# Weight-chunk splitting: low halves formed by an accumulating DMA, with the loads, counts and waits around it

A Trainium2 kernel in raw Bass, reviewed for correctness before it was run.

## The reference

~~~python
import math
import jax, jax.numpy as jnp
from jax import lax
import numpy as np
D_MODEL = 1024
BATCH = 1
SEQ = 512
DEPTH = 1
DEC_BATCH = 8
DEC_SEQ = 16
PAST_LEN = 512
CHUNK = 64
D_CONV = 1024
CONV_W = 3
N_RET_HEADS = 4
RET_DK = 256
RET_DV = 512
D_RET_QK = N_RET_HEADS * RET_DK
D_RET_V = N_RET_HEADS * RET_DV
D_FF = 2816
ROPE_BASE = 10000.0
LN_EPS = 1e-5
GN_EPS = 1e-6
ALPHA = (2 * DEPTH) ** 0.25
BETA = (8 * DEPTH) ** -0.25
SPLITS = (D_CONV, D_CONV, D_CONV, D_RET_QK, D_RET_QK, D_RET_V, D_RET_V, D_MODEL, D_MODEL)
D_IN = sum(SPLITS)
kernel_name = "hybrid_shortconv_retention_macaron_deepnorm_step"
def layer_norm(x, g, b):
    xf = x.astype(jnp.float32)
    mu = xf.mean(-1, keepdims=True)
    var = jnp.square(xf - mu).mean(-1, keepdims=True)
    return ((xf - mu) * lax.rsqrt(var + LN_EPS)).astype(x.dtype) * g + b
def swiglu(x, w_up, w_down):
    a, b = jnp.split(x @ w_up, 2, axis=-1)
    return (jax.nn.silu(a) * b) @ w_down
def rotary(x, pos):
    half = x.shape[-1] // 2
    inv_freq = ROPE_BASE ** (-jnp.arange(half, dtype=jnp.float32) / half)
    ang = pos[:, None] * inv_freq[None, :]
    cos = jnp.cos(ang)[None, :, None, :].astype(x.dtype)
    sin = jnp.sin(ang)[None, :, None, :].astype(x.dtype)
    x1, x2 = x[..., :half], x[..., half:]
    return jnp.concatenate([x1 * cos - x2 * sin, x1 * sin + x2 * cos], axis=-1)
def retention_log_gamma():
    return jnp.log(1.0 - 2.0 ** (-5.0 - jnp.arange(N_RET_HEADS, dtype=jnp.float32)))
def retention_block(q, k, v, S, lg):
    L = q.shape[1]
    idx = jnp.arange(L, dtype=jnp.float32)
    diff = idx[:, None] - idx[None, :]
    decay = jnp.where(diff[None] >= 0,
                      jnp.exp(lg[:, None, None] * jnp.maximum(diff, 0.0)[None]), 0.0)
    scores = jnp.einsum('blhd,bmhd->bhlm', q, k) * decay[None]
    intra = jnp.einsum('bhlm,bmhe->blhe', scores, v)
    cross_dec = jnp.exp(lg[None, :] * (idx[:, None] + 1.0))
    cross = jnp.einsum('blhd,bhde->blhe', q, S) * cross_dec[None, :, :, None]
    k_dec = k * jnp.exp(lg[None, :] * (L - 1.0 - idx[:, None]))[None, :, :, None]
    S_new = jnp.exp(lg * L)[None, :, None, None] * S + jnp.einsum('blhd,blhe->bhde', k_dec, v)
    return intra + cross, S_new
def retention_seq(q, k, v, S0):
    lg = retention_log_gamma()
    B, T, H, _ = q.shape
    if T <= CHUNK:
        return retention_block(q, k, v, S0, lg)
    n = T // CHUNK
    def to_chunks(a):
        return a.reshape(B, n, CHUNK, H, a.shape[-1]).swapaxes(0, 1)
    def step(S, qkv):
        qc, kc, vc = qkv
        o, S = retention_block(qc, kc, vc, S, lg)
        return S, o
    S_fin, o = lax.scan(step, S0, (to_chunks(q), to_chunks(k), to_chunks(v)))
    o = o.swapaxes(0, 1).reshape(B, T, H, o.shape[-1])
    return o, S_fin
def short_conv(u, buf, w):
    T = u.shape[1]
    ext = jnp.concatenate([buf.astype(u.dtype), u], axis=1)
    y = sum(ext[:, j:j + T] * w[j] for j in range(CONV_W))
    return y, ext[:, -(CONV_W - 1):]
def mixer(x, pos, conv_buf, S0, w_in, conv_w, w_conv_br, w_ret_br, w_out):
    B, T, _ = x.shape
    offsets = np.cumsum(SPLITS)[:-1].tolist()
    cb, cc, ch, q, k, v, g, gc, gr = jnp.split(x @ w_in, offsets, axis=-1)
    yc, new_buf = short_conv(cc * ch, conv_buf, conv_w)
    y_conv = (cb * yc) @ w_conv_br
    qh = rotary(q.reshape(B, T, N_RET_HEADS, RET_DK), pos).astype(jnp.float32)
    kh = (rotary(k.reshape(B, T, N_RET_HEADS, RET_DK), pos) * (RET_DK ** -0.5)).astype(jnp.float32)
    vh = v.reshape(B, T, N_RET_HEADS, RET_DV).astype(jnp.float32)
    o, S_new = retention_seq(qh, kh, vh, S0.astype(jnp.float32))
    mu = o.mean(-1, keepdims=True)
    var = jnp.square(o - mu).mean(-1, keepdims=True)
    o = ((o - mu) * lax.rsqrt(var + GN_EPS)).astype(x.dtype).reshape(B, T, D_RET_V)
    y_ret = (o * jax.nn.silu(g)) @ w_ret_br
    m = jax.nn.sigmoid(gc) * y_conv + jax.nn.sigmoid(gr) * y_ret
    return m @ w_out, new_buf, S_new.astype(x.dtype)
def layer(x, pos, conv_buf, S0, ln1_g, ln1_b, ffn1_w_up, ffn1_w_down, w_in, conv_w, w_conv_br,
          w_ret_br, w_out, ln2_g, ln2_b, ffn2_w_up, ffn2_w_down, ln3_g, ln3_b):
    x = layer_norm(ALPHA * x + 0.5 * swiglu(x, ffn1_w_up, ffn1_w_down), ln1_g, ln1_b)
    h, new_buf, S_new = mixer(x, pos, conv_buf, S0, w_in, conv_w, w_conv_br, w_ret_br, w_out)
    x = layer_norm(ALPHA * x + h, ln2_g, ln2_b)
    x = layer_norm(ALPHA * x + 0.5 * swiglu(x, ffn2_w_up, ffn2_w_down), ln3_g, ln3_b)
    return x, new_buf, S_new
def setup_inputs(seed: int = 0) -> dict:
    key = jax.random.key(seed)
    ks = jax.random.split(key, 24)
    f32 = jnp.float32
    def nrm(k, shape, scale):
        return jax.random.normal(k, shape, f32) * scale
    def gain(k):
        return 1.0 + nrm(k, (DEPTH, D_MODEL), 0.02)
    def bias(k):
        return nrm(k, (DEPTH, D_MODEL), 0.02)
    col_scale = jnp.concatenate([
        jnp.full((n,), BETA if i in (2, 5) else 1.0, f32) for i, n in enumerate(SPLITS)])
    return {
        "x_prompt": nrm(ks[0], (BATCH, SEQ, D_MODEL), 1.0),
        "x_sample": nrm(ks[1], (DEC_BATCH, DEC_SEQ, D_MODEL), 1.0),
        "cache_conv": nrm(ks[2], (DEPTH, DEC_BATCH, CONV_W - 1, D_CONV), 1.0),
        "state_ret": nrm(ks[3], (DEPTH, DEC_BATCH, N_RET_HEADS, RET_DK, RET_DV), 1.0),
        "ln1_g": gain(ks[4]),
        "ln1_b": bias(ks[5]),
        "ffn1_w_up": nrm(ks[6], (DEPTH, D_MODEL, 2 * D_FF), D_MODEL ** -0.5),
        "ffn1_w_down": nrm(ks[7], (DEPTH, D_FF, D_MODEL), BETA * D_FF ** -0.5),
        "w_in": nrm(ks[8], (DEPTH, D_MODEL, D_IN), D_MODEL ** -0.5) * col_scale,
        "conv_w": nrm(ks[9], (DEPTH, CONV_W, D_CONV), CONV_W ** -0.5),
        "w_conv_br": nrm(ks[10], (DEPTH, D_CONV, D_MODEL), BETA * D_CONV ** -0.5),
        "w_ret_br": nrm(ks[11], (DEPTH, D_RET_V, D_MODEL), BETA * D_RET_V ** -0.5),
        "w_out": nrm(ks[12], (DEPTH, D_MODEL, D_MODEL), BETA * D_MODEL ** -0.5),
        "ln2_g": gain(ks[13]),
        "ln2_b": bias(ks[14]),
        "ffn2_w_up": nrm(ks[15], (DEPTH, D_MODEL, 2 * D_FF), D_MODEL ** -0.5),
        "ffn2_w_down": nrm(ks[16], (DEPTH, D_FF, D_MODEL), BETA * D_FF ** -0.5),
        "ln3_g": gain(ks[17]),
        "ln3_b": bias(ks[18]),
    }
def reference(x_prompt, x_sample, cache_conv, state_ret, ln1_g, ln1_b, ffn1_w_up, ffn1_w_down,
              w_in, conv_w, w_conv_br, w_ret_br, w_out, ln2_g, ln2_b, ffn2_w_up, ffn2_w_down,
              ln3_g, ln3_b):
    Bp, Tp, _ = x_prompt.shape
    Ts = x_sample.shape[1]
    pos_p = jnp.arange(Tp, dtype=jnp.float32)
    pos_s = PAST_LEN + jnp.arange(Ts, dtype=jnp.float32)
    yp, ys = x_prompt, x_sample
    conv_p, ret_p, conv_s, ret_s = [], [], [], []
    for l in range(DEPTH):
        params = (ln1_g[l], ln1_b[l], ffn1_w_up[l], ffn1_w_down[l], w_in[l], conv_w[l],
                  w_conv_br[l], w_ret_br[l], w_out[l], ln2_g[l], ln2_b[l], ffn2_w_up[l],
                  ffn2_w_down[l], ln3_g[l], ln3_b[l])
        buf0 = jnp.zeros((Bp, CONV_W - 1, D_CONV), x_prompt.dtype)
        S0 = jnp.zeros((Bp, N_RET_HEADS, RET_DK, RET_DV), jnp.float32)
        yp, cbp, sp = layer(yp, pos_p, buf0, S0, *params)
        ys, cbs, ss = layer(ys, pos_s, cache_conv[l], state_ret[l], *params)
        conv_p.append(cbp)
        ret_p.append(sp)
        conv_s.append(cbs)
        ret_s.append(ss)
    conv_prompt = jnp.stack(conv_p)
    ret_prompt = jnp.stack(ret_p)
    conv_sample = jnp.stack(conv_s)
    ret_sample = jnp.stack(ret_s)
    return (yp, ys, conv_prompt, ret_prompt, conv_sample, ret_sample)
_drawn_inputs = setup_inputs
def setup_inputs(seed=0):
    import zlib
    import numpy as np
    out = dict(_drawn_inputs(seed))
    spreads = {}
    factors = {'ln2_g': 2.717, 'ln2_b': 2.836, 'ln3_g': 2.875, 'ln3_b': 2.903}
    for name, (base, spread) in spreads.items():
        noise = np.random.default_rng([zlib.crc32(name.encode()), seed]).standard_normal(out[name].shape)
        drawn = base * np.exp(spread * noise) if base else spread * noise
        out[name] = __import__('jax').numpy.asarray(drawn.astype(out[name].dtype))
    for name, factor in factors.items():
        out[name] = (out[name] * factor).astype(out[name].dtype)
    return out
~~~

## The kernel before

This version passed the check below.

Parts that the change does not touch are left out, as marked.

~~~python
from contextlib import ExitStack
import concourse.bass as bass
import numpy as np
from concourse import mybir
D = 1024
NP, NS_, TS = 512, 8, 16
NT = NP + NS_ * TS
TT = NT // 128
PT = NP // 128
HALF = NT // 2
KT = D // 128
D_FF = 2816
FT = D_FF // 128
PAIRS = 10
GROUPS = (2, 4, 4, 4, 4, 4)
H, DK, DV = 4, 256, 512
PAST_LEN = 512
ALPHA = 2.0 ** 0.25
LN_EPS, GN_EPS = 1e-5, 1e-6
ROPE_BASE = 10000.0
EARLY = 3
FIRST_UNITS = 4
FIRST_HI = 4
IDLE_START = 16
LEVEL = 512
ADDED = 2
LEAD = 1
X_PIECES = [(half, range(k, k + 2)) for half in range(2) for k in range(0, KT, 2)]
NSPL = 3
FIRST_PARTS = [(0, (u,)) for u in range(4)] + [(j, us) for j in range(1, KT // 2) for us in ((0, 1, 2), (3,))]
FIRST_LOADS = [(0, 0, 2), (0, 2, 4)] + [(j, 0, 4) for j in range(1, KT // 2)]
FFN_CHUNKS = 4 + FT
QUADS = 2 * PAIRS
NQRAW = 2
HEAD_CHUNKS = 9
SWISH_TILES = 3
GATE_UNITS = 6
CHUNKS = 2 * FFN_CHUNKS + GATE_UNITS + KT + H * HEAD_CHUNKS + KT
HEAD_BANKS = 62
SECOND, LAST = FFN_CHUNKS, CHUNKS - FFN_CHUNKS
DOWN_PARTS, OUT_PARTS = 4, KT // 2 + 1
DOWN_LATE, OUT_LATE = (3, 0, 2, 1), (1, 0, 3, 4, 2)
EXTRA_SLOT = {FIRST_UNITS - 1: NSPL + 2, SECOND - 1: NSPL, SECOND: NSPL,
              LAST - OUT_PARTS + 1: NSPL, LAST - OUT_PARTS + 2: NSPL + 1, LAST + 1: NSPL, CHUNKS - 1: NSPL + 1}
FIRST_IN_DEAD = (SECOND - 1, LAST - OUT_PARTS + 1, LAST - OUT_PARTS + 2)
def release_order():
    return ([c for c in range(SECOND - DOWN_PARTS)] + [SECOND - DOWN_PARTS + n for n in DOWN_LATE] +
            [c for c in range(SECOND, LAST - OUT_PARTS)] + [LAST - OUT_PARTS + n for n in OUT_LATE] +
            [c for c in range(LAST, CHUNKS)])
RELEASES = release_order()
def released(c):
    return RELEASES.index(c) + 1
def slots():
    holds, out = [None] * NSPL, []
    for c in range(CHUNKS):
        if c in EXTRA_SLOT:
            out.append(EXTRA_SLOT[c])
            continue
        r = min(range(NSPL), key=lambda n: -1 if holds[n] is None else released(holds[n]))
        holds[r] = c
        out.append(r)
    return out
SLOTS = slots()
def slot_of(c):
    return SLOTS[c]
def used_before(c):
    earlier = [e for e in range(c) if SLOTS[e] == SLOTS[c]]
    return released(earlier[-1]) if earlier else 0
HEADS = SECOND + GATE_UNITS + KT
VALUES_BY_ACT = [HEADS + HEAD_CHUNKS * i + 3 for i in range(H)]
OUT_BY_ACT = list(range(LAST - OUT_PARTS + 2, LAST))
DOWN_BY_ACT = [LAST + FIRST_UNITS, LAST + FIRST_UNITS + 1]
BY_ACT = VALUES_BY_ACT + OUT_BY_ACT + DOWN_BY_ACT
def loads_of_slot(c):
    return sum(SLOTS[e] == SLOTS[c] for e in range(FIRST_HI, c + 1))
def high_loads_of_slot(c):
    return sum(SLOTS[e] == SLOTS[c] and e not in BY_ACT for e in range(FIRST_HI, c + 1))
PROJECTIONS = [(what, j) for j, more in enumerate((("s0", "s1", "gc1"), ("s2", "s3", "gr1"), ("s4", "gc2", "gr2"),
                                                 ("s5", "gc3")))
               for what in ("cc", "ch", "q", "k") + more + ("cb",)]
QUAD_COUNT = (QUADS, len(PROJECTIONS), QUADS)
QUAD_START = (0, QUADS, QUADS + len(PROJECTIONS))
QUAD_GROUP = (4, len(PROJECTIONS), 4)
PROJ = QUAD_START[1]
PROJ_BANKS = 2 * 4 + 3 * QUADS + 2 * TT * len(GROUPS) + 2 * TT + 2 * 4
HEADS_BANKS = PROJ_BANKS + 3 * len(PROJECTIONS) + 1 + 2 * 2 + 2 * KT
def stage_of(n):
    return sum(n >= at for at in QUAD_START[1:])
def local(n):
    return n - QUAD_START[stage_of(n)]
def ffn_index(n):
    return n if n < QUADS else n - len(PROJECTIONS)
def banks_of(n):
# ... lines 94 to 98 left out
def swishes(q):
    return sum(is_swish(p) for p in range(q))
def swish_tiles(n):
    return [(n, 0), (n, 1)] if n < H else [(2 * (n - H) + m, 2) for m in range(2)]
def is_spilled(q):
    return PROJECTIONS[q][0] in ("q", "k") or is_gate(q) or is_swish(q)
def spills(q, parity):
    return sum(is_spilled(p) for p in range(parity, q, 2))
def gates_made(q):
    return 4 + sum(is_gate(p) for p in range(q + 1))
GATES = gates_made(len(PROJECTIONS) - 1) + 2
HT_S, HT_M, HT_Q, HT_K, HT_G, HT_W = 0, 512, 640, 768, 773, 776
class Count:
    def __init__(self, at=0):
        self.at = at
# ... lines 114 to 120 left out
SLOT = {A11: 0, S12: 1, A12: 3, S3: 4, A22: 5, S4: 6}
def operand_order(stage):
    order = [(0, what) for what in range(6)]
    quads, group = QUAD_COUNT[stage], QUAD_GROUP[stage]
    for q in range(quads):
        starts, ends = q % group == 0, q % group == group - 1
        if starts and q + 1 < quads:
            order.append((q + 1, A11))
        if q + 1 < quads:
            order += [(q + 1, S12), (q + 1, A12), (q + 1, S3)]
            if not ends and q + 2 < quads:
                order.append((q + 2, A11))
            order += [(q + 1, A22), (q + 1, S4)]
    assert len(order) == len(set(order)) == 6 * quads
    return order
PLACE = [{item: n for n, item in enumerate(operand_order(stage))} for stage in range(3)]
# ... lines 137 to 149 left out
LINK = [{item: n for n, item in enumerate(chain_order(stage))} for stage in range(3)]
# ... lines 151 to 162 left out
T_HIGH_ORDER = (0, 2, 1, 3)
T_AT = [(0, 1, 2, 3), (0, 1, 2, 3), (0, 1, 3, 2)]
T_LOW_ORDER = [(0, 2, 1, 3) if stage == 2 else (0, 1, 2, 3) for stage in range(3)]
def lows_of_x(stage, t):
    return 4 * stage + T_LOW_ORDER[stage].index(t) + 1
EARLY_PIECES = HIGH_ORDER = LOW_ORDER = [(t, q) for q in range(2) for t in range(EARLY)]
EARLY_BANK = {(0, 0): 5, (1, 0): 4, (2, 0): 0, (0, 1): 1, (1, 1): 3, (2, 1): 5}
HIGHS_BEFORE = {q: 1 + max(n for n, piece in enumerate(HIGH_ORDER) if piece[1] <= q) for q in range(2)}
LATE_PIECES = [(t, q) for q in range(2) for t in range(EARLY, TT)]
# ... lines 172 to 183 left out
def build_layer(nc, a):
    f32, f32r = mybir.dt.float32, mybir.dt.float32r
    ALU, ACT = mybir.AluOpType, mybir.ActivationFunctionType
    ctx = ExitStack()
    with ctx:
        def sb(name, shape, dt=f32):
            return ctx.enter_context(nc.sbuf_tensor(name, shape, dt))
        def sem(name):
            return ctx.enter_context(nc.semaphore(name))
# ... lines 193 to 304 left out
        wh_x.append(Region(z_at + 4 * D * PT).take("wh_f", [128, D], f32r))
        def w_raw(s):
            return raw[:, s, :] if s < NSPL else raw_x[s - NSPL][:, :]
        def w_hi(s):
            return wh[:, s, :] if s < NSPL else wh_x[s - NSPL][:, :]
        def w_lo(s):
            return wl[:, s, :] if s < NSPL else wl_x[s - NSPL][:, :]
        def first_part(plain, beside, n):
            j, us = FIRST_PARTS[n]
            c = slice(256 * j, 256 * j + 256)
            if us == (FIRST_UNITS - 1,):
                return beside[2][:, c]
            return plain[:, us[0], c] if len(us) == 1 else plain[:, us[0]:us[-1] + 1, c]
        def staged_part(n):
            j, us = FIRST_PARTS[n]
            return opening[:, j, us[0], :] if len(us) == 1 else opening[:, j, us[0]:us[-1] + 1, :]
        def load_of_part(n):
            j, us = FIRST_PARTS[n]
            return next(m for m, (i, u0, u1) in enumerate(FIRST_LOADS) if i == j and u0 <= us[0] < u1)
        ps = ctx.enter_context(nc.psum_tensor("ps", [128, 8, 512], f32))
        raw_loaded = [sem(f"raw_loaded{i}") for i in range(NSPL + 2)]
        hi_loaded = [sem(f"hi_loaded{i}") for i in range(NSPL + 2)]
        chunk_split = sem("chunk_split")
        first_loaded = [sem(f"first_loaded{n}") for n in range(len(FIRST_LOADS))]
        lead_hi, first_hi, first_low, hi_made = (sem(n) for n in ("lead_hi", "first_hi", "first_low", "hi_made"))
        quad_loaded = [sem(f"quad_loaded{i}") for i in range(2 * NQRAW)]
        pool_sums, later_sums = sem("pool_sums"), sem("later_sums")
        quad_hi, quad_ready = sem("quad_hi"), sem("quad_ready")
        chain_full, chain_copied = sem("chain_full"), sem("chain_copied")
        y_full = sem("y_full")
        c22_made, quad_summed = sem("c22_made"), sem("quad_summed")
        sig_made, h_summed, h_hi = sem("sig_made"), sem("h_summed"), sem("h_hi")
        t_summed, t_hi, t_ready = sem("t_summed"), sem("t_hi"), sem("t_ready")
        chunk_used = sem("chunk_used")
        psum_full, psum_free = sem("psum_full"), sem("psum_free")
        x_in = [sem(f"x_in{n}") for n in range(len(X_PIECES))]
        consts_in, z_in, z_late_in, ln_in, table_in, rope_in, cache_in = (
            sem(n) for n in ("consts_in", "z_in", "z_late_in", "ln_in", "table_in", "rope_in", "cache_in"))
        gate_made, gates_saved = sem("gate_made"), sem("gates_saved")
        spilled = [sem(f"spilled{i}") for i in range(2)]
        last_gates_saved, mix_saved = sem("last_gates_saved"), sem("mix_saved")
# ... lines 346 to 412 left out
        assert U_S0 + 8 == HEAD_BANKS
        def slot_free(engine, c):
            if c == CHUNKS - 1:
                engine.wait_ge(chain_full, chained(QUAD_START[2] + QUADS - 1, P7))
            elif c == FIRST_IN_DEAD[0]:
                engine.wait_ge(chain_full, chained(QUADS - 1, P7))
            elif c in FIRST_IN_DEAD:
                engine.wait_ge(psum_full, HEADS_BANKS + H * HEAD_BANKS)
            elif used_before(c):
                engine.wait_ge(chunk_used, used_before(c))
        def load_first(engine, n):
            j, u0, u1 = FIRST_LOADS[n]
            engine.dma_start(opening[:, j, u0:u1, :], a["opening"][j, :, u0:u1, :]).then_inc(first_loaded[n], 16)
        @block.sync
        def _(sync):
            ck, qk = Count(), Count()
            def load(n):
                for _ in range(n):
                    c = ck.at
                    r = slot_of(c)
                    slot_free(sync, c)
                    sync.dma_start(w_raw(r), a["weights"][c]).then_inc(raw_loaded[r], 16)
                    ck.add()
            def load_quad(stage):
                n = qk.at
                if n == QUAD_START[stage] + QUAD_COUNT[stage] + (NQRAW if stage == 0 else 0):
                    return
                for part, what in ((0, S3), (1, A22)):
                    slot = 2 * (n % NQRAW) + part
                    if n >= NQRAW:
                        sync.wait_ge(quad_ready, operand(n - NQRAW, what))
                    sync.dma_start(qraw[:, slot, :], a["quads"][2 * n + part]).then_inc(quad_loaded[slot], 16)
                qk.add()
            def load_x(n):
                half, ks = X_PIECES[n]
                f = slice(ks[0], ks[-1] + 1)
                sync.dma_start(x_first[:, half, f, :], a["x_T"][:, half, f, :]).then_inc(x_in[n], 16)
            def ffn(k):
                if k == 0:
                    load_x(0)
# ... lines 453 to 458 left out
                    for n in range(KT // 2, len(X_PIECES)):
                        load_x(n)
                    ck.add(FIRST_UNITS)
                    load_quad(0)
                    load_quad(0)
# ... lines 464 to 473 left out
            def spill(q):
                if not is_spilled(q):
                    return
                what, j = PROJECTIONS[q]
                if is_gate(q):
                    sync.wait_ge(gate_made, gates_made(q))
                    at = 2 * int(what[2])
                    dst = a["gate_c" if what[1] == "c" else "gate_r"][:, at:at + 2, :]
                elif is_swish(q):
                    sync.wait_ge(swish_made, swishes(q + 1))
                    (h0, m0), (h1, m1) = swish_tiles(int(what[1]))
                    dst = (a["swish"][h0, :, m0:m1 + 1, :] if h0 == h1 else
                           a["swish"][h0:h1 + 1, :, m0, :].rearrange("h p c -> p h c"))
                else:
                    sync.wait_ge(psum_free, PROJ_BANKS + 3 * (q + 1))
                    dst = a["qk"][j, "qk".index(what)]
                sync.dma_start(dst, tiles_of(ctp[q % 2])).then_inc(spilled[q % 2], 16)
            def projections():
                load(4)
                fourth = SECOND + FIRST_UNITS - 1
                sync.wait_ge(raw_loaded[slot_of(fourth)], 16 * loads_of_slot(fourth))
                sync.wait_ge(hi_loaded[slot_of(fourth)], 16 * high_loads_of_slot(fourth))
                for t0, t1 in ((0, EARLY), (EARLY, TT)):
                    sync.wait_ge(z_ready, t1)
                    sync.dma_start(a["z_scratch"][:, t0:t1, :], z[:, t0:t1, :]).then_inc(z_saved, 16)
                load(2)
                load_quad(1)
                load(1)
                sync.wait_ge(gate_made, 4)
                sync.dma_start(a["gate_c"][:, 0:2, :], yr[:, 0:2, :]).then_inc(gates_saved, 16)
                sync.dma_start(a["gate_r"][:, 0:2, :], yr[:, 2:4, :]).then_inc(gates_saved, 16)
                for q in range(1, len(PROJECTIONS)):
                    load_quad(1)
                    spill(q - 1)
                load(2)
                sync.wait_ge(conv_ready, KT)
                sync.wait_ge(gates_saved, 32)
                for p in range(2):
                    sync.wait_ge(spilled[p], 16 * spills(len(PROJECTIONS), p))
# ... lines 513 to 538 left out
                sync.dma_start(mix[:, ms, :], a["mix"][:, ms, :]).then_inc(mix_in[n], 16)
                if n in (0, 2):
                    load(1)
            load(KT)
            sync.wait_ge(merged_ready, KT)
            for slot in range(4):
                sync.wait_ge(state_out[slot], 32 * H)
            load_quad(2)
            load_quad(2)
            ffn(1)
            for t in range(ADDED, TT - 1):
                sync.wait_ge(y_done, t - ADDED + 1)
                sync.dma_start(y_rows(t), y[:, t, :]).then_inc(y_out, 16)
            sync.wait_ge(y_done, TT - ADDED + 1)
            sync.dma_start(cols(1, 512, y_rows(TT - 1)), cols(1, 512, y[:, TT - 1, :])).then_inc(y_out, 16)
            assert (ck.at, qk.at) == (CHUNKS, sum(QUAD_COUNT))
        @block.gpsimd
        def _(pool):
            ck, hk, qk = Count(FIRST_HI), Count(FIRST_HI), Count()
            def high(n):
                while hk.at < min(n, CHUNKS):
                    c = hk.at
                    r = slot_of(c)
                    if c not in BY_ACT:
                        slot_free(pool, c)
                        pool.dma_start(w_hi(r), a["weights"][c]).then_inc(hi_loaded[r], 16)
                    hk.add()
            def low():
                c = ck.at
                high(c + 1)
                r = slot_of(c)
                pool.wait_ge(raw_loaded[r], 16 * loads_of_slot(c))
                if c in BY_ACT:
                    pool.wait_ge(hi_made, BY_ACT.index(c) + 1)
                else:
                    pool.wait_ge(hi_loaded[r], 16 * high_loads_of_slot(c))
                pool.tensor_tensor(w_lo(r), w_raw(r), w_hi(r).bitcast(f32), ALU.subtract).then_inc(chunk_split, 1)
                ck.add()
            def sums(stage):
                n = qk.at
                if n == QUAD_START[stage] + QUAD_COUNT[stage]:
                    return
                c0, c1 = 2 * (n % NQRAW), 2 * (n % NQRAW) + 1
                for c in (c0, c1):
                    pool.wait_ge(quad_loaded[c], 16 * (n // NQRAW + 1))
                if n:
                    pool.wait_ge(quad_ready, operand(n - 1, S12))
                pool.tensor_tensor(qs[:, 0, :], qraw[:, c0, 512:1024], qraw[:, c1, 512:1024],
                                   ALU.add).then_inc(pool_sums, 1)
                if n:
                    pool.wait_ge(quad_ready, operand(n - 1, S3))
                pool.tensor_tensor(qs[:, 2, :], qraw[:, c0, 0:512], qraw[:, c0, 512:1024],
                                   ALU.add).then_inc(pool_sums, 1)
                qk.add()
            def all_sums(stage):
                n = qk.at
                sums(stage)
                pool.wait_ge(pool_sums, 2 * n + 1)
                pool.tensor_tensor(qs[:, 1, :], qs[:, 0, :], quad_source(n, A11), ALU.add).then_inc(later_sums, 1)
                pool.wait_ge(later_sums, 2 * n + 1)
                pool.wait_ge(quad_ready, operand(n - 1, S4))
                pool.tensor_tensor(qs[:, 3, :], qs[:, 1, :], quad_source(n, A12), ALU.add).then_inc(later_sums, 1)
            def ffn(k):
                if k == 0:
                    sums(0)
                else:
                    high(ck(4))
                    pool.wait_ge(z_ready, TT + EARLY)
                    low()
                    low()
                    low()
                    pool.wait_ge(z_ready, 2 * TT)
                    low()
                high(ck(2))
                low()
                low()
                sums(2 * k)
                for g in range(1, len(GROUPS)):
                    high(ck(3))
                    for part in range(3):
                        sums(2 * k)
                        if (g, part) == (len(GROUPS) - 1, 2):
                            pool.wait_ge(c22_made, QUAD_START[2 * k] + QUADS - 1)
                        low()
                    if (k, g) == (0, len(GROUPS) - 1):
# ... lines 624 to 626 left out
                    if g == len(GROUPS) - 1:
                        high(ck(1))
                        pool.wait_ge(h_summed, PAIRS * (k + 1))
                    low()
            def projections():
                high(ck(4))
                pool.wait_ge(z_ready, EARLY)
                low()
                low()
                low()
                pool.wait_ge(z_ready, TT)
                low()
                pool.wait_ge(t_ready, 4 * 1 + 4)
                sums(1)
                for _ in range(3):
# ... lines 642 to 647 left out
            for _ in range(KT - 1 + H * HEAD_CHUNKS + KT - 1):
                high(ck(2))
                low()
            low()
            all_sums(2)
            ffn(1)
            pool.wait_ge(y_biased, 16)
            for t in range(ADDED):
                pool.wait_ge(y_scaled, t + 1)
                pool.dma_start(y_rows(t), y[:, t, :], accum_op=ALU.add).then_inc(y_added, 16)
        @block.tensor
        def _(pe):
            ck, bk, hr, zr, hd, kc = (Count() for _ in range(6))
            owed = [False]
            def mm(out, lhs, rhs, start, stop, adds=False):
                ins = nc.tensor.matmul(out, lhs, rhs, start=start, stop=stop, skip_group_check=adds)
                if owed[0]:
                    owed[0] = False
                    ins.then_inc(chunk_used, 1)
                return ins
            def mm3(out, lhs, rhs, start, stop, adds=False):
                mm(out, lhs[1], rhs[0], start, False, adds)
                mm(out, lhs[0], rhs[1], False, False, adds)
                return mm(out, lhs[0], rhs[0], False, stop, adds)
            def bank(n=1):
                b = bk.at % 8
                if bk.past(8):
                    pe.wait_ge(psum_free, bk(n - 8))
                bk.add(n)
                return b
            def chunk():
                s = slot_of(ck.at)
                ck.add()
                if ck() > FIRST_HI:
                    pe.wait_ge(chunk_split, ck(-FIRST_HI))
                return s
            def idle_products(n, b):
                for _ in range(n):
                    mm(ps[:, b, 0:HALF], ones[:, 0:128], ones[:, :], True, True)
            def unit(w_of, x_hi, x_lo, kts, x_wait=None):
                b = bank(2)
                for half in range(2):
                    c = slice(half * HALF, (half + 1) * HALF)
                    for k in range(kts):
                        if x_wait:
                            x_wait(half, k)
                        last = mm3(ps[:, (b + half) % 8, 0:HALF], w_of(k), (x_hi[:, k, c], x_lo[:, k, c]),
                                   k == 0, k == kts - 1)
                    last.then_inc(psum_full, 1)
            def by_halves(own, w_ofs, x, kts, before_half, chunk_each=False, before_unit=None,
                          before_k=None):
                for half in range(2):
                    before_half(half)
                    c = slice(half * HALF, (half + 1) * HALF)
                    for u, w_of in enumerate(w_ofs):
# ... lines 703 to 709 left out
                        if half == 1:
                            last.then_inc(psum_full, 2)
                            owed[0] = chunk_each
            def unit_of_chunk(x_hi=xh, x_lo=xl, x_wait=None):
                s = chunk()
                unit(lambda k: (cols(k, 128, w_hi(s)), cols(k, 128, w_lo(s))), x_hi, x_lo, KT, x_wait)
                owed[0] = True
            def natural(n_chunks, l_hi, l_lo, before=None, led=None):
                b0 = bk.at - LEAD if led is not None else bk.at
                def product(s, k, t):
                    if k == 0:
                        bank()
                    tok, kk = slice(t * 128, (t + 1) * 128), k % 2
                    last = mm3(ps[:, (b0 + t) % 8, :], (l_hi[:, k, tok], l_lo[:, k, tok]),
                               (cols(kk, 512, w_hi(s)), cols(kk, 512, w_lo(s))),
                               k == 0, k == 2 * n_chunks - 1)
                    if k == 2 * n_chunks - 1:
                        last.then_inc(psum_full, 1)
                for c in range(n_chunks):
                    leads = led is not None and c == 0
                    s = led if leads else chunk()
                    for kk in range(2):
                        if before and not leads:
                            before(2 * c + kk)
                        for t in range(LEAD if leads else 0, TT):
                            product(s, 2 * c + kk, t)
                    owed[0] = True
            def out_products():
                b0 = bk.at
                done = {}
                def product(s, half, k, t):
# ... lines 741 to 745 left out
                    last = mm3(ps[:, (b0 + at) % 8, :], (xh[:, k, tok], xl[:, k, tok]),
                               (cols(kk, 512, w_hi(s)), cols(kk, 512, w_lo(s))), n == 1, n == KT)
                    if n == KT:
                        last.then_inc(psum_full, 1)
# ... lines 750 to 771 left out
            def last_products(b0, bank_of, freed):
                done = {(t, 0): 2 for t in range(LEAD)}
                def product(s, half, k, t):
# ... lines 775 to 778 left out
                    last = mm3(ps[:, (b0 + bank_of(t, half)) % 8, :], (hh[:, k, tok], hl[:, k, tok]),
                               (cols(kk, 512, w_hi(s)), cols(kk, 512, w_lo(s))), n == 1, n == 4)
                    if n == 4:
                        last.then_inc(psum_full, 1)
# ... lines 783 to 1001 left out
            def first_units():
# ... lines 1003 to 1020 left out
                used.append(s0)
                pe.wait_ge(hi_loaded[s0], 16 * high_loads_of_slot(ck.at))
                for q in range(2):
                    ks = range(4 * q, 4 * q + 4)
# ... lines 1025 to 1046 left out
                used.append(s)
                pe.wait_ge(hi_loaded[s], 16 * high_loads_of_slot(ck.at))
                pe.wait_ge(x_kept, kept + 3)
                for k in range(KT):
# ... lines 1051 to 1204 left out
        def _(act):
# ... lines 1206 to 1363 left out
            def to_T(pieces):
# ... lines 1365 to 1367 left out
                for n, piece in enumerate(HIGH_ORDER if early else pieces):
                    act.wait_ge(psum_full, at + pieces.index(piece) + 1)
                    high_part(*piece, banks[piece])
                    if early and n + 1 == HIGHS_BEFORE[0]:
                        natural_part(*LOW_ORDER[0], banks[LOW_ORDER[0]])
                for piece in LOW_ORDER[1:] if early else pieces:
# ... lines 1374 to 1376 left out
            load_first(act, 1)
            act.wait_ge(ones_made, 1)
            copy(rt[:, 1, TT:TT + 1], ones[:, 0:1].bitcast(f32))
            def first_hi_part(n):
                act.wait_ge(first_loaded[load_of_part(n)], 16)
                copy(first_part(wh, wh_x, n), staged_part(n)).then_inc(first_hi, 1)
            for n, (half, ks) in enumerate(X_PIECES):
                c, f = slice(half * HALF, (half + 1) * HALF), slice(ks[0], ks[-1] + 1)
                act.wait_ge(x_in[n], 16)
                result(copy(xh[:, f, c], x_first[:, half, f, :]))
                for part, (j, us) in enumerate(FIRST_PARTS):
                    if part and (half, j) == (0, n):
                        first_hi_part(part)
            act.dma_start(z[:, 0:PT - 1, :], a["x_prompt"][0:NP - 128, :].rearrange("(t p) d -> p t d", p=128)
                          ).then_inc(z_in, 16)
            ffn(0)
            for what in (A11, S12, A12, S3, A22, S4):
                quad_hi_part(PROJ, what)
            act.wait_ge(chunk_split, FFN_CHUNKS - FIRST_HI)
            ln_load(1)
            roots_and_to_T(1)
            act.wait_ge(consts_in, 32)
            def state_load(i):
                for slot in range(4):
                    act.dma_start(state[:, slot, :].rearrange("p (k e) -> p k e", k=2),
                                  dram_state("state_ret", 0, slot, i)).then_inc(state_in[slot], 16)
            def table_load(i):
                act.dma_start(ht[:, :], one(a["tables"][bass.ds(i, 1)].rearrange("o p k -> p o k"))
                              ).then_inc(table_in, 16)
            def qk_load(i):
                for n, raw_tile in enumerate((q_raw, k_raw)):
                    act.dma_start(raw_tile[:, :, :], a["qk"][i, n]).then_inc(qk_in, 16)
            def unit_gate(out):
                b = full(2)
                nc.scalar.activation(two(out), pair(b), ACT.Sigmoid).then_inc(gate_made, 1)
            def projections():
                x_hi_parts(1)
# ... lines 1414 to 1455 left out
            def chunk_hi_part(c):
                r = slot_of(c)
                act.wait_ge(raw_loaded[r], 16 * loads_of_slot(c))
                copy(w_hi(r), w_raw(r)).then_inc(hi_made, 1)
            def head(i):
                u0 = bk.at
# ... lines 1462 to 1586 left out
        def _(dve):
            bk, ad, st, hr, zr, root, lo, xc = (Count() for _ in range(8))
            V = nc.vector
# ... lines 1590 to 1608 left out
            def quad_lo_part(n, what):
# ... lines 1610 to 1612 left out
                tt(quad_slot(wql, what), quad_source(n, what), quad_slot(wqh, what).bitcast(f32),
                   ALU.subtract).then_inc(quad_ready, 1)
            def second_sum(n):
                dve.wait_ge(pool_sums, 2 * n + 1)
# ... lines 1617 to 1624 left out
            def x_sum(stage, n):
# ... lines 1626 to 1633 left out
                if n == 1:
                    if stage == 1:
                        dve.wait_ge(chunk_used, released(SECOND))
                    ins = tt(t3, b22, b12, ALU.subtract)
                if n == 2:
# ... lines 1639 to 1649 left out
            def x_lo_parts(stage, js=range(4)):
                dve.wait_ge(t_summed, 4 * stage + 4)
                for t in T_LOW_ORDER[stage][js[0]:js[-1] + 1]:
                    dve.wait_ge(t_hi, 4 * stage + T_HIGH_ORDER.index(t) + 1)
                    at = T_AT[stage][t]
                    tt(tl[:, at, :], t32[:, at, :], th[:, at, :].bitcast(f32), ALU.subtract).then_inc(t_ready, 1)
            def plain_tile(u, sums_inside=False):
                act_result()
# ... lines 1658 to 1669 left out
                act_result()
                tt(hl[:, u, :], h32[:, :], hh[:, u, :].bitcast(f32), ALU.subtract).then_inc(h_ready, 1)
            def h_lo_part(n):
                m = ffn_index(n)
                at = 2 * (m // 2 % 2)
                for h0, n_h in h_parts(m):
                    h = slice(at + h0, at + h0 + n_h)
                    dve.wait_ge(h_hi, 2 * (m // 2) + h0 + n_h)
                    tt(by_tile(hl[:, h, :]), quad_tile(1)[:, 2 * h0:2 * (h0 + n_h), :], by_tile(hh[:, h, :].bitcast(f32)),
                       ALU.subtract).then_inc(h_ready, n_h)
            def tile(v, m):
                return tiles_of(v)[:, m, :]
# ... lines 1682 to 1734 left out
            def quad(n):
# ... lines 1736 to 1757 left out
                elif m:
                    dve.wait_ge(h_summed, m // 2)
                tt(c[:, 3, :], pu[:, n % 2, 2, :], ps[:, w, 0:HALF], ALU.subtract).then_inc(c22_made, 1)
                if prepares:
                    quad_lo_part(n + 1, A12)
# ... lines 1763 to 1805 left out
            def projections():
# ... lines 1807 to 1821 left out
                for k in range(KT):
                    dve.wait_ge(conv_hi, k + 1)
                    tt(zl[:, k, :], yr[:, k, :], zh[:, k, :].bitcast(f32), ALU.subtract).then_inc(conv_ready, 1)
                dve.wait_ge(gate_made, GATES)
                banks_freed(4)
# ... lines 1827 to 1880 left out
            def down(scale, half, tiles=range(TT), residual=z):
# ... lines 1882 to 1886 left out
                dve.wait_ge(psum_free, bk())
            def ask_root(c0, c1, eps, per=None):
                var = mv[:, c0:c1, 1]
                root.add()
                if per is None:
                    V.tensor_scalar(rt[:, 0, c0:c1], var, eps, None, ALU.add).then_inc(root_asked, 1)
                else:
                    V.tensor_scalar(rt[:, 0, c0:c1], var, per, eps, ALU.mult, ALU.add).then_inc(root_asked, 1)
            def inv_root(c0, c1, eps, per=None):
                ask_root(c0, c1, eps, per)
                inv_of_root(c0, c1)
# ... lines 1898 to 2026 left out
            def to_T(pieces):
                early = pieces is EARLY_PIECES
                at = bk.at
                for t, q in LOW_ORDER if early else pieces:
# ... lines 2031 to 2036 left out
                    tt(xl[:, part[0], part[1]], ps[:, b, :].rearrange("p (a b) -> p a b", a=4),
                       xh[:, part[0], part[1]].bitcast(f32), ALU.subtract).then_inc(x_low, 1)
                bk.add(len(pieces))
            def highs(low, piece):
                return low if piece in LATE_PIECES else (low - 1) // (2 * TT) * 2 * TT + HIGH_ORDER.index(piece) + 1
            def first_low_part(n):
# ... lines 2043 to 2046 left out
                tt(first_part(wl, wl_x, n), staged_part(n), first_part(wh, wh_x, n).bitcast(f32),
                   ALU.subtract).then_inc(first_low, 1)
            V.memset(ones[:, :].bitcast(f32), 1.0).then_inc(ones_made, 1)
            dve.wait_ge(first_loaded[0], 16)
            V.tensor_copy(first_part(wh, wh_x, 0), staged_part(0)).then_inc(lead_hi, 1)
            first_low_part(0)
            for n, (half, ks) in enumerate(X_PIECES):
                c, f = slice(half * HALF, (half + 1) * HALF), slice(ks[0], ks[-1] + 1)
                act_result()
                tt(xl[:, f, c], x_first[:, half, f, :], xh[:, f, c].bitcast(f32), ALU.subtract).then_inc(x_ready, 1)
                for part, (j, us) in enumerate(FIRST_PARTS):
                    if part and (half, j) == (0, n):
# ... lines 2059 to 2064 left out
            def normalise(b, c, out, freed=1):
                V.tensor_scalar(out, ps[:, b, :], mv[:, c, 0:1], rt[:, 2, c:c + 1],
                                ALU.subtract, ALU.mult).then_inc(psum_free, freed)
            def signal_head():
                after()
# ... lines 2070 to 2082 left out
            def head(i):
# ... lines 2084 to 2088 left out
                for t in range(TT):
                    b = full()
                    act_result()
                    hi, lo = (vh[:, t, :], vl[:, t, :]) if t < PT else (v4[0][:, :], v4[1][:, :])
                    tt(lo, ps[:, b, :], hi.bitcast(f32), ALU.subtract).then_inc(psum_free, 1)
                bk.add(U_SC - U_K)
                def decayed(j, c0, n, at, more=0):
# ... lines 2096 to 2203 left out
                def merge_lo(m):
                    dve.wait_ge(merged_hi, m + 1)
                    tt(xl[:, m, :], yr[:, m, :], xh[:, m, :].bitcast(f32), ALU.subtract).then_inc(merged_ready, 1)
                added = {}
                if i == 0:
# ... lines 2209 to 2257 left out
def rope_tables():
# ... lines 2259 to 2261 left out
    pos = np.concatenate([np.arange(NP), np.tile(PAST_LEN + np.arange(TS), NS_)]).astype(f)
    ang = (inv[:, None] * pos[None, :]).astype(f)
    return np.cos(ang).astype(f), np.sin(ang).astype(f)
IN_AT = dict(zip(("cb", "cc", "ch", "q", "k", "v", "g", "gc", "gr"),
# ... lines 2266 to 2324 left out
def kernel(x_prompt, x_sample, cache_conv, state_ret, ln1_g, ln1_b, ffn1_w_up, ffn1_w_down, w_in, conv_w,
# ... lines 2326 to 2358 left out
    args = {k[3:]: nc.dram_tensor(k, v.shape, mybir.dt.float32, kind="ExternalInput").ap() for k, v in ins.items()}
    args |= {k: nc.dram_tensor(f"out_{k}", s, mybir.dt.float32, kind="ExternalOutput").ap() for k, s in outs.items()}
    args["z_scratch"] = nc.dram_tensor("z_scratch", (128, TT, D), mybir.dt.float32, kind="Internal").ap()
    for name, shape in (("qk", (H, 2, 128, 2, NT)), ("swish", (H, 128, SWISH_TILES, NT)), ("gate_c", (128, KT, NT)), ("gate_r", (128, KT, NT)),
                        ("mix", (128, KT, NT))):
        args[name] = nc.dram_tensor(f"{name}_scratch", shape, mybir.dt.float32, kind="Internal").ap()
# ... lines 2365 to 2371 left out
~~~

## The change

Most weight chunks no longer get a separate raw load on the sync queue followed by a two-input subtraction on GpSimd. GpSimd now loads the rounded high half, writes its negation into the chunk's raw buffer, and lets an accumulating DMA add the original weights there, which leaves weight minus high half. Chunks listed in `BY_ACT` keep the old path of raw load, ScalarE rounding and GpSimd subtraction. A `low_loaded` semaphore per slot tells TensorE when a low half is ready, and `chunk_split` now counts only the `BY_ACT` chunks.

~~~diff
--- before.py
+++ after.py
@@ -71,9 +71,9 @@
 OUT_BY_ACT = list(range(LAST - OUT_PARTS + 2, LAST))
 DOWN_BY_ACT = [LAST + FIRST_UNITS, LAST + FIRST_UNITS + 1]
 BY_ACT = VALUES_BY_ACT + OUT_BY_ACT + DOWN_BY_ACT
 def loads_of_slot(c):
-    return sum(SLOTS[e] == SLOTS[c] for e in range(FIRST_HI, c + 1))
+    return sum(SLOTS[e] == SLOTS[c] and e in BY_ACT for e in range(FIRST_HI, c + 1))
 def high_loads_of_slot(c):
     return sum(SLOTS[e] == SLOTS[c] and e not in BY_ACT for e in range(FIRST_HI, c + 1))
 PROJECTIONS = [(what, j) for j, more in enumerate((("s0", "s1", "gc1"), ("s2", "s3", "gr1"), ("s4", "gc2", "gr2"),
                                                  ("s5", "gc3")))
@@ -323,9 +323,10 @@
             return next(m for m, (i, u0, u1) in enumerate(FIRST_LOADS) if i == j and u0 <= us[0] < u1)
         ps = ctx.enter_context(nc.psum_tensor("ps", [128, 8, 512], f32))
         raw_loaded = [sem(f"raw_loaded{i}") for i in range(NSPL + 2)]
         hi_loaded = [sem(f"hi_loaded{i}") for i in range(NSPL + 2)]
-        chunk_split = sem("chunk_split")
+        chunk_split, high_negated = sem("chunk_split"), sem("high_negated")
+        low_loaded = [sem(f"low_loaded{i}") for i in range(NSPL + 2)]
         first_loaded = [sem(f"first_loaded{n}") for n in range(len(FIRST_LOADS))]
         lead_hi, first_hi, first_low, hi_made = (sem(n) for n in ("lead_hi", "first_hi", "first_low", "hi_made"))
         quad_loaded = [sem(f"quad_loaded{i}") for i in range(2 * NQRAW)]
         pool_sums, later_sums = sem("pool_sums"), sem("later_sums")
@@ -429,10 +430,11 @@
             def load(n):
                 for _ in range(n):
                     c = ck.at
                     r = slot_of(c)
-                    slot_free(sync, c)
-                    sync.dma_start(w_raw(r), a["weights"][c]).then_inc(raw_loaded[r], 16)
+                    if c in BY_ACT:
+                        slot_free(sync, c)
+                        sync.dma_start(w_raw(r), a["weights"][c]).then_inc(raw_loaded[r], 16)
                     ck.add()
             def load_quad(stage):
                 n = qk.at
                 if n == QUAD_START[stage] + QUAD_COUNT[stage] + (NQRAW if stage == 0 else 0):
@@ -490,9 +492,8 @@
                 sync.dma_start(dst, tiles_of(ctp[q % 2])).then_inc(spilled[q % 2], 16)
             def projections():
                 load(4)
                 fourth = SECOND + FIRST_UNITS - 1
-                sync.wait_ge(raw_loaded[slot_of(fourth)], 16 * loads_of_slot(fourth))
                 sync.wait_ge(hi_loaded[slot_of(fourth)], 16 * high_loads_of_slot(fourth))
                 for t0, t1 in ((0, EARLY), (EARLY, TT)):
                     sync.wait_ge(z_ready, t1)
                     sync.dma_start(a["z_scratch"][:, t0:t1, :], z[:, t0:t1, :]).then_inc(z_saved, 16)
@@ -553,9 +554,9 @@
             sync.dma_start(cols(1, 512, y_rows(TT - 1)), cols(1, 512, y[:, TT - 1, :])).then_inc(y_out, 16)
             assert (ck.at, qk.at) == (CHUNKS, sum(QUAD_COUNT))
         @block.gpsimd
         def _(pool):
-            ck, hk, qk = Count(FIRST_HI), Count(FIRST_HI), Count()
+            ck, hk, qk, nk = Count(FIRST_HI), Count(FIRST_HI), Count(), Count()
             def high(n):
                 while hk.at < min(n, CHUNKS):
                     c = hk.at
                     r = slot_of(c)
@@ -566,14 +567,19 @@
             def low():
                 c = ck.at
                 high(c + 1)
                 r = slot_of(c)
-                pool.wait_ge(raw_loaded[r], 16 * loads_of_slot(c))
                 if c in BY_ACT:
+                    pool.wait_ge(raw_loaded[r], 16 * loads_of_slot(c))
                     pool.wait_ge(hi_made, BY_ACT.index(c) + 1)
+                    pool.tensor_tensor(w_lo(r), w_raw(r), w_hi(r).bitcast(f32), ALU.subtract).then_inc(chunk_split, 1)
                 else:
                     pool.wait_ge(hi_loaded[r], 16 * high_loads_of_slot(c))
-                pool.tensor_tensor(w_lo(r), w_raw(r), w_hi(r).bitcast(f32), ALU.subtract).then_inc(chunk_split, 1)
+                    pool.tensor_scalar(w_raw(r), w_hi(r).bitcast(f32), -1.0, None, ALU.mult).then_inc(high_negated, 1)
+                    nk.add()
+                    pool.wait_ge(high_negated, nk())
+                    pool.dma_start(w_raw(r), a["weights"][c], accum_op=ALU.add,
+                                   max_dma_last_dim=4 * D).then_inc(low_loaded[r], 16)
                 ck.add()
             def sums(stage):
                 n = qk.at
                 if n == QUAD_START[stage] + QUAD_COUNT[stage]:
@@ -675,12 +681,14 @@
                     pe.wait_ge(psum_free, bk(n - 8))
                 bk.add(n)
                 return b
             def chunk():
-                s = slot_of(ck.at)
+                c, s = ck.at, slot_of(ck.at)
                 ck.add()
-                if ck() > FIRST_HI:
-                    pe.wait_ge(chunk_split, ck(-FIRST_HI))
+                if c in BY_ACT:
+                    pe.wait_ge(chunk_split, BY_ACT.index(c) + 1)
+                elif c >= FIRST_HI:
+                    pe.wait_ge(low_loaded[s], 16 * high_loads_of_slot(c))
                 return s
             def idle_products(n, b):
                 for _ in range(n):
                     mm(ps[:, b, 0:HALF], ones[:, 0:128], ones[:, :], True, True)
@@ -1391,9 +1399,9 @@
                           ).then_inc(z_in, 16)
             ffn(0)
             for what in (A11, S12, A12, S3, A22, S4):
                 quad_hi_part(PROJ, what)
-            act.wait_ge(chunk_split, FFN_CHUNKS - FIRST_HI)
+            act.wait_ge(low_loaded[slot_of(SECOND - 1)], 16 * high_loads_of_slot(SECOND - 1))
             ln_load(1)
             roots_and_to_T(1)
             act.wait_ge(consts_in, 32)
             def state_load(i):
~~~

## The check

The check is the build for the chip, then a run in the instruction-level simulator with its race detector on. The run must end, and the outputs must be finite and agree with the reference within bounds. The ways it can end:

A. it passes
B. a data race: two accesses to the same memory (SBUF, PSUM or DRAM) that nothing orders, a PSUM bank conflict among them
C. a semaphore race: a wait that different increments can meet, or an increment or clear that is not ordered with a wait and can change what the wait sees
D. deadlock or hang: instructions wait on each other for ever, whether the build finds the cycle, the simulator stops, or the run times out
E. NaN or inf turns up in an output or on the way
F. wrong values: finite, but they differ from the reference by more than the check allows
G. a read of memory that was never written or still holds another tile's data, or an access out of bounds
H. the build refuses the kernel: no space, an operand or instruction that the hardware rules do not allow, or a check of the builder such as low-precision accumulation
I. the chip stops the program with an error

## The review, before the run

**Where the low half lands.** This place deserves the least trust. The new path writes `w_raw(r)`, while TensorE still reads `w_lo(s)`, as in `cols(k, 128, w_lo(s))`. It is right only if `raw`/`wl` and `raw_x`/`wl_x` are the same bytes, and their allocation is not shown.

The old code points that way. Sync loaded `w_raw(r)` only after `slot_free(sync, c)`, which for ordinary slots waits for TensorE to finish the slot's previous chunk. A separate raw buffer would have been free once the old chunk was split. Shared bytes also explain why the accumulate targets the f32 view: an f32r destination would be a cast.

**Order within one chunk.**
- `high` waits on `slot_free(pool, c)` before loading `w_hi(r)`.
- `low` waits on `hi_loaded[r]`, negates, then waits on `high_negated` at `nk()` before the DMA reads and rewrites `w_raw(r)`. `nk` advances once per negation, so the value is exact.
- TensorE waits on `low_loaded[s]`. Its `chunk_used` increment then frees the slot for pool or sync.
- A second low DMA on a slot therefore cannot be in flight beside the first.

**Counts.**
- `SECOND` = 26, `LAST` = 84, `CHUNKS` = 110.
- `BY_ACT` = 43, 52, 61, 70, 81, 82, 83, 88, 89. It is ascending, so `BY_ACT.index(c) + 1` matches the order in which pool increments `chunk_split` (nine in all).
- `loads_of_slot` now counts only the raw loads sync still issues. ACT's `chunk_hi_part` and pool's `BY_ACT` branch use the same function.
- `low_loaded` is incremented for exactly the chunks that `high_loads_of_slot` counts.
- Slot 3 holds 25, 26, 80, 85, so its low counts are 16, 32, 48, 64.
- Slot 4 holds 81 (`BY_ACT`) and 109, so 109 waits for 16.
- Slot 5 holds only chunk 3, below `FIRST_HI`, so five semaphores suffice.

**Extra slots.** Chunks 25, 80 and 109 wait on `chain_full` or `psum_full` through the same `slot_free`. The raw region is now written by pool after that wait, so it keeps the guard sync used. DVE's `chunk_used, released(SECOND)` wait still follows every access to chunk 26.

**Other waits.** ACT's wait before `ln_load(1)` becomes `low_loaded[3] >= 16`. That DMA is issued after chunk 25's negation completes, so pool's earlier compute is still ordered before it. The removed `raw_loaded` wait in sync's `projections()` concerned chunk 29, which sync no longer loads. The leading products that wait only on `hi_loaded` read only the high half, if the hidden code then takes the low half through `chunk()`.

**Waits dropped from sync.** Sync used to pass `slot_free` for every chunk, and a later sync DMA could have leaned on that. The visible ones have waits of their own, among them `z_ready`, `gate_made`, `quad_ready`, `merged_ready`, `state_out`. Chunks 81 to 83 keep the late head and output waits. The start of the `mix` loading is hidden, so a race there stays possible.

**Deadlock.** Pool calls `low` in the same places and needs no producer beyond those it needed before. Its only new wait is on its own negation. Sync waits less. No cycle appears.

**Build rules.** The Trainium skill's DMA page allows accumulation only on the GpSimd path, and this DMA is there. Source and destination are both f32. A row is 1024 elements, under the 2048-element CCE limit that page gives. The `y_rows` store already accumulates, though into DRAM. `max_dma_last_dim=4 * D` cannot split a 1024-element, 4096-byte row in either unit. The low half is no longer produced with an f32r output.

**Numerics.** `-hi + w` gives the same exact fp32 difference as `w - hi`. The residue has few significant bits, so skipping the f32r output rounding should cost at most about the last bit of the weight.

Chances: A 0.70, B 0.08, C 0.02, D 0.03, E 0.02, F 0.04, G 0.03, H 0.07, I 0.01.

Forecast: A

## The result

The version read memory that it had not written, or went out of bounds.

~~~text
RuntimeError: Attempt to read data for sbuf tensor wl_49 (id: 10) accessed memory that's potentially conflicting with
  - raw (line 190, 
~~~

## The repair

A later version passed the same check. Against the failing version:

~~~diff
--- before.py
+++ after.py
@@ -568,22 +568,22 @@
                 c = ck.at
                 high(c + 1)
                 r = slot_of(c)
                 if c in BY_ACT:
                     pool.wait_ge(raw_loaded[r], 16 * loads_of_slot(c))
                     pool.wait_ge(hi_made, BY_ACT.index(c) + 1)
                     pool.tensor_tensor(w_lo(r), w_raw(r), w_hi(r).bitcast(f32), ALU.subtract).then_inc(chunk_split, 1)
                 else:
                     pool.wait_ge(hi_loaded[r], 16 * high_loads_of_slot(c))
-                    pool.tensor_scalar(w_raw(r), w_hi(r).bitcast(f32), -1.0, None, ALU.mult).then_inc(high_negated, 1)
+                    pool.tensor_scalar(w_lo(r), w_hi(r).bitcast(f32), -1.0, None, ALU.mult).then_inc(high_negated, 1)
                     nk.add()
                     pool.wait_ge(high_negated, nk())
-                    pool.dma_start(w_raw(r), a["weights"][c], accum_op=ALU.add,
+                    pool.dma_start(w_lo(r), a["weights"][c], accum_op=ALU.add,
                                    max_dma_last_dim=4 * D).then_inc(low_loaded[r], 16)
                 ck.add()
             def sums(stage):
                 n = qk.at
                 if n == QUAD_START[stage] + QUAD_COUNT[stage]:
                     return
                 c0, c1 = 2 * (n % NQRAW), 2 * (n % NQRAW) + 1
                 for c in (c0, c1):
                     pool.wait_ge(quad_loaded[c], 16 * (n // NQRAW + 1))
~~~

## Why

**The fault.** On the new path both writers of the low half use the name `w_raw(r)`, and its reader uses another name. Pool runs `pool.tensor_scalar(w_raw(r), w_hi(r).bitcast(f32), -1.0, None, ALU.mult)`. It then runs `pool.dma_start(w_raw(r), a["weights"][c], accum_op=ALU.add, ...)`. TensorE takes its low operand from `w_lo(s)`, as in `cols(k, 128, w_lo(s))`. For slots below `NSPL` these are the tensors `raw` and `wl`. After this change no line of the non-`BY_ACT` branch writes `w_lo(r)` at all.

**How the message comes about.** The simulator refuses a matmul's read of bytes that still belong to another tensor. The message says that data was being read for `wl_49` and that the memory is potentially conflicting with `raw`, so the two tensors very likely overlap.

In the version before, `pool.tensor_tensor(w_lo(r), w_raw(r), w_hi(r).bitcast(f32), ALU.subtract)` read `raw` and wrote `wl`. The last write before the matmul therefore went through the name the matmul reads. In the failing version the last writes are the negation and the accumulate, both through `raw`. The read through `wl` then meets bytes that belong to `raw`.

**Which chunk.** `low()` starts at `FIRST_HI` = 4. By `slots()`, chunks 0, 1 and 2 take slots 0, 1 and 2, and chunk 3 takes extra slot 5. Chunk 4 then takes slot 0, whose holder is released first. Chunk 4 is not in `BY_ACT`, so it is the first chunk on the new path, and its slot is one of those held in `raw` and `wl`. The message as printed names neither a chunk nor the reading instruction, so chunk 4 is the likely place rather than a shown one.

**The order of events was not at fault.** The wait on `low_loaded[s]` can be met only after the accumulate has finished. No missing wait is needed to explain the message.

**The repair.** Two lines change. The negation becomes `pool.tensor_scalar(w_lo(r), ...)` and the accumulate becomes `pool.dma_start(w_lo(r), ...)`. Both belong to the cure:
- The accumulate reads its destination before it writes it. The negation must therefore fill the same tensor.
- The accumulate must end in the tensor that TensorE reads.

With both moved, writer and reader use one tensor, whatever the exact placement of `raw` relative to `wl`. That is a cure and not only a way round the check. The semaphores, the counts, `slot_free` and the `BY_ACT` branch are unchanged in the repair. The later version passed, so no other part of the change needed repair to pass.

**Not settled.** The allocation of `raw` and `wl` is not printed. The message points to an overlap, not that each slot of `raw` starts where the same slot of `wl` starts. Whether the failing version would have given values within bounds had the read been allowed is therefore unknown (not run). The same holds for any effect of writing the low half as f32 instead of in the dtype of `wl`.

## On a chip

An engine operand is a start address with steps and counts, as the Trainium skill's page "SBUF — State Buffer" states, so nothing on the chip would object to the tensor's name. If each slot of `raw` coincides with that of `wl`, the matmul would find the intended difference, in f32 form; if the overlap is only partial, it would read wrong low halves. The allocation is not shown and no chip run is shown, so harm on the chip is open.

## The review in hindsight

The review found the place but drew the wrong conclusion. It wrote: "It is right only if `raw`/`wl` and `raw_x`/`wl_x` are the same bytes". Shared bytes were taken as sufficient, without asking whether the simulator accepts a read through one tensor of bytes last written through another. Letter G names that case: memory that "still holds another tile's data".

The diff, read with the matmul operands printed in the kernel, came close to deciding it. The new branch contains no write to `w_lo(r)`, yet `w_lo(s)` is what the matmul reads. With separate bytes the low half would be stale or unwritten; with shared bytes it belongs to `raw`. Both cases lead away from A, unless the two names are views of one tensor, which the hidden allocation left open; yet G was given 0.03.

The remark "an f32r destination would be a cast" was offered as a reason for choosing `w_raw`. It is no obstacle: the DMA page allows casts on the GpSimd path, and the existing load into `w_hi(r)` already fills an f32r buffer there. The repair's accumulate into `w_lo(r)` passed. The counts, the semaphore order and the absence of deadlock agree with the repaired version's pass.

## What to carry to other kernels

When a change drops the instruction that wrote a buffer, search for every remaining write through the name the consumer reads. If none is left, and the names are not views of one tensor, the consumer reads stale or unwritten bytes, or bytes that belong to another tensor, which the simulator refuses when the consumer is a matmul. Where two tensors overlap, the last write before a matmul operand is read must go through the tensor being read, or the simulator refuses the read. An accumulating DMA and the instruction that prepares its destination must both target the tensor that will be consumed.
